# A change to a kernel

A Trainium2 kernel in raw Bass. Each change is traced through the code before it is run; then its result is given, and at the end why.

## The inputs

From the reference program:

~~~python
D_MODEL = 1024
BATCH = 1
SEQ = 256
DEPTH = 2
GRID_W = 64
CTX_LEN = 256
HEAD_DIM = 64
A_HEADS = 8
A_KV_HEADS = 2
A_GROUP = A_HEADS // A_KV_HEADS
B_HEADS = 4
C_GROUPS = 4
C_GROUP_DIM = 64
C_WIDTH = C_GROUPS * C_GROUP_DIM
POOL_WINDOWS = (2, 4, 8, 16)
NA_WIN_ROWS = 8
NA_WIN_COLS = 16
Q_BLOCK = 128
ROPE_THETA = 10000.0
AXIS_ROPE_DIM = HEAD_DIM // 2
N_BRANCHES = 3
D_FF = 2816
N_EXPERTS = 8
TOP_K = 2
D_FF_EXPERT = 3584
N_DENSE_LAYERS = (DEPTH + 1) // 2
N_MOE_LAYERS = DEPTH // 2
EPS = 1e-6
A_Q = A_HEADS * HEAD_DIM
A_KV = A_KV_HEADS * HEAD_DIM
B_W = B_HEADS * HEAD_DIM
IN_SPLITS = (A_Q, A_KV, A_KV, B_W, B_W, B_W, C_WIDTH, N_BRANCHES * D_MODEL)
IN_COLS = sum(IN_SPLITS)
kernel_name = "hybrid_parallel_gqa_natten_pool_moe_diffusion"
_drawn_inputs = setup_inputs
def setup_inputs(seed: int = 0) -> dict:
    key = jax.random.key(seed)
    ks = jax.random.split(key, 32)
    f32 = jnp.float32
    D = D_MODEL
    def nrm(k, shape, scale):
        return jax.random.normal(k, shape, f32) * scale
    return {
        "x": nrm(ks[0], (BATCH, SEQ, D), 1.0),
        "c": nrm(ks[1], (BATCH, D), 1.0),
        "ctx": nrm(ks[2], (BATCH, CTX_LEN, D), 1.0),
        "c_ctx": nrm(ks[3], (D,), 1.0),
        "w_mod": nrm(ks[4], (DEPTH, D, 6 * D), 0.5 * D ** -0.5),
        "b_mod": nrm(ks[5], (DEPTH, 6 * D), 0.02),
        "norm1_g": 1.0 + nrm(ks[6], (DEPTH, D), 0.02),
        "norm2_g": 1.0 + nrm(ks[7], (DEPTH, D), 0.02),
        "w_in": nrm(ks[8], (DEPTH, D, IN_COLS), D ** -0.5),
        "q_norm_g": 1.0 + nrm(ks[9], (DEPTH, HEAD_DIM), 0.02),
        "k_norm_g": 1.0 + nrm(ks[10], (DEPTH, HEAD_DIM), 0.02),
        "na_rel_bias": nrm(ks[11], (DEPTH, B_HEADS, 2 * NA_WIN_ROWS - 1, 2 * NA_WIN_COLS - 1), 0.5),
        "pool_w": nrm(ks[12], (DEPTH, C_GROUPS, C_GROUP_DIM, C_GROUP_DIM), C_GROUP_DIM ** -0.5),
        "pool_scale": 1.0 + nrm(ks[13], (DEPTH, C_WIDTH), 0.1),
        "w_branch_a": nrm(ks[14], (DEPTH, A_Q, D), A_Q ** -0.5),
        "w_branch_b": nrm(ks[15], (DEPTH, B_W, D), B_W ** -0.5),
        "w_branch_c": nrm(ks[16], (DEPTH, C_WIDTH, D), C_WIDTH ** -0.5),
        "w_out": nrm(ks[17], (DEPTH, D, D), D ** -0.5),
        "ffn_w1": nrm(ks[18], (N_DENSE_LAYERS, D, D_FF), D ** -0.5),
        "ffn_w3": nrm(ks[19], (N_DENSE_LAYERS, D, D_FF), D ** -0.5),
        "ffn_w2": nrm(ks[20], (N_DENSE_LAYERS, D_FF, D), D_FF ** -0.5),
        "router_w": nrm(ks[21], (N_MOE_LAYERS, D, N_EXPERTS), D ** -0.5),
        "router_b": nrm(ks[22], (N_MOE_LAYERS, N_EXPERTS), 0.01),
        "moe_w1": nrm(ks[23], (N_MOE_LAYERS, N_EXPERTS, D, D_FF_EXPERT), D ** -0.5),
        "moe_w3": nrm(ks[24], (N_MOE_LAYERS, N_EXPERTS, D, D_FF_EXPERT), D ** -0.5),
        "moe_w2": nrm(ks[25], (N_MOE_LAYERS, N_EXPERTS, D_FF_EXPERT, D), D_FF_EXPERT ** -0.5),
        "final_g": 1.0 + nrm(ks[26], (D,), 0.02),
    }
def setup_inputs(seed=0):
    import zlib
    import numpy as np
    out = dict(_drawn_inputs(seed))
    spreads = {}
    factors = {'norm1_g': 7.039,
     'norm2_g': 3.814,
     'q_norm_g': 8.0,
     'k_norm_g': 8.0,
     'na_rel_bias': 5.724,
     'router_b': 4.63,
     'final_g': 2.79}
    for name, (base, spread) in spreads.items():
        noise = np.random.default_rng([zlib.crc32(name.encode()), seed]).standard_normal(out[name].shape)
        drawn = base * np.exp(spread * noise) if base else spread * noise
        out[name] = __import__('jax').numpy.asarray(drawn.astype(out[name].dtype))
    for name, factor in factors.items():
        out[name] = (out[name] * factor).astype(out[name].dtype)
    return out
~~~

## The kernel

This version passes the check below. Parts that the changes do not touch are left out, as marked.

~~~python
from contextlib import ExitStack
import numpy as np
import concourse.bass as bass
from concourse import mybir
F32 = mybir.dt.float32
F32R = mybir.dt.float32r
I32 = mybir.dt.int32
ALU = mybir.AluOpType
ACT = mybir.ActivationFunctionType
AX = mybir.AxisListType.X
P = 128
D = 1024
DC = D // P
S = 256
T = 2 * S
CTX, LAT = 0, 1
DEPTH = 2
HD = 64
# ... lines 19 to 22 left out
PART_CHUNKS = (8, 8, 6)
# ... lines 24 to 41 left out
N_CONST = _at
# ... lines 43 to 59 left out
def attention_steps(layer):
    return [(p, t) for p, (_, _, stream) in enumerate(attention_pairs(layer))
# ... lines 62 to 73 left out
def schedule():
# ... lines 75 to 81 left out
    def norm(key):
        fills.append(("stat", key))
        if key == (0, 2):
            slabs.extend([("w1", 0, 0), ("w3", 0, 0)])
# ... lines 86 to 92 left out
    for layer in range(DEPTH):
# ... lines 94 to 129 left out
        if layer == 0:
            for part, n in enumerate(PART_CHUNKS):
                for s in range(n // 2):
                    if (part, s) != (0, 0):
                        slabs.extend([("w1", part, s), ("w3", part, s)])
                    fills.extend([("w1", part, s, 0), ("w1", part, s, 1), ("w3", part, s, 0), ("w3", part, s, 1)])
# ... lines 136 to 138 left out
    fills.extend(("logit", t) for t in range(2))
    fills.extend(("turn", i) for i in range(3))
    fills.append(("prefix",))
# ... lines 142 to 155 stand in the diff
    kind = slab[0]
    if kind == "mod":
        return ("mod", slab[1] // 2)
    if kind == "in":
        _, layer, s = slab
        if s >= W_IN_GATE:
            b, j = divmod(s - W_IN_GATE, 4)
# ... lines 163 to 168 left out
    if kind in ("w1", "w3"):
# ... lines 170 to 191 left out
def build(nc, a):
    with ExitStack() as ctx:
        base = -(-nc.sbuf_base // 32) * 32
        def at(name, kb, shape, dt=F32):
            return nc.alloc_sbuf_tensor_at(name, shape, dt, offset=base + -(-int(kb * 1024) // 32) * 32)
# ... lines 197 to 223 left out
        XT = at("XT", 116, [P, DC, T])
        H_HI = at("H_HI", 132, [P, DC, T], F32R)
        H = at("H", 132, [P, DC, T])
        BIAS = at("BIAS", 148, [P, 2, 4, S])
        POOL = at("POOL", 156, [P, 2, 4, S])
        PR = at("PR", 164, [P, 2, 2, T])
# ... lines 230 to 236 stand in the diff
        PW = at("PW", 188, [P, 2, P])
        CONST = at("CONST", 189, [P, N_CONST])
        VEC = at("VEC", 195, [P, N_VEC])
# ... lines 240 to 277 left out
        def const(name, p0=0, p1=P):
            lo, hi = CONST_COLS[name]
            return CONST[p0:p1, lo:hi]
# ... lines 281 to 283 left out
        ident, ones, eps = const("ident"), const("ones"), const("eps")
        MOD = [small["mod0"], small["mod1"]]
        def mod_vec(layer, part, chunk, stream):
            col = (part * DC + chunk) * 2 + (1 - stream)
            return MOD[layer][:, col:col + 1]
# ... lines 289 to 294 stand in the diff
        start_in = [sem(f"start_in{i}") for i in MOD_AT_START]
        side_in = [sem(f"side_in{i}") for i in range(2)]
# ... lines 297 to 307 left out
        sq_ready = {k: sem(f"sq_ready{i}") for i, k in enumerate(norms)}
# ... lines 309 to 334 left out
        last_turn, htok_act, htok_dve = sem("last_turn"), sem("htok_act"), sem("htok_dve")
        weights_turned, scatter_ready = sem("weights_turned"), sem("scatter_ready")
        moe_hi_ready, moe_lo_ready = sem("moe_hi_ready"), sem("moe_lo_ready")
# ... lines 338 to 355 left out
        def wait_parts(eng, key):
            eng.wait_ge(lo_pool, SPLITS[key] + 1)
            if key in SHARED:
                eng.wait_ge(lo_dve, SHARED.index(key) + 1)
# ... lines 360 to 366 left out
        def dve_cols(key):
            if key == ("in", 0, 1):
                return 3 * SLAB // 4
            return SLAB // 2 if key in SHARED else 0
        def slab_size(key):
            return PART_CHUNKS[key[1]] * 256 if key[0] == "w2" else SLAB
# ... lines 373 to 385 left out
        def stream_low_part(eng, engine, k, done):
            eng.wait_ge(moe_hi_ready, k + 1)
            wait_stream_slab(eng, k)
            n = k % MOE_SPLIT
            engine.tensor_tensor(moe_lo[n][:], moe_slab[k % MOE_RING][:], moe_hi[n][:].bitcast(F32), ALU.subtract)\
                .then_inc(done, 1)
# ... lines 392 to 425 left out
        def _(sp):
            def slab_source(key):
# ... lines 428 to 436 left out
                _, part, i = key
# ... lines 438 to 465 left out
            sp.dma_start(XT[:].rearrange("p k n -> p (k n)"), a["xt"]).then_inc(x_in, 16)
            sp.dma_start(CONST[:], a["consts"]).then_inc(consts_in, 16)
# ... lines 468 to 496 left out
            def wait_split(k, i):
                sp.wait_ge(moe_lo_ready, i * N_EXPERT_SLABS + k + 1)
# ... lines 499 to 513 left out
            for k in range(MOE_RING, len(STREAM)):
                sp.wait_ge(moe_lo_ready, k - MOE_RING + 1)
# ... lines 516 to 534 left out
        def _(pool):
            lo_of = iter(SPLITS)
            def next_low_part():
                key = next(lo_of)
                low_part(pool, nc.gpsimd, key, dve_cols(key), slab_size(key), lo_pool)
# ... lines 540 to 548 left out
            for _ in range(2):
                next_low_part()
# ... lines 551 to 553 left out
            for _ in range(2, W_IN_GATE + 2):
                next_low_part()
            wait_full(pool, ("poolw", 0, 1))
            small_loads(1)
            for _ in range(W_IN_GATE + 2, W_IN_GATE + 20):
                next_low_part()
            for _ in range(2):
                next_low_part()
            h_low_parts((0, 2))
            q = 0
            for part, n in enumerate(PART_CHUNKS):
                for s in range(n // 2):
                    next_low_part()
                    for m in range(2):
                        pool.wait_ge(hid_hi_ready, q + 1)
                        nc.gpsimd.tensor_tensor(HID_LO[:, 2 * s + m, :], HID[:, q % 4, :],
                                                HID_HI[:, 2 * s + m, :].bitcast(F32), ALU.subtract)\
# ... lines 571 to 580 stand in the diff
            assert next(lo_of, None) is None
            def final(again):
                pool.wait_ge(final_rrms, again + 1)
# ... lines 584 to 589 left out
        def _(pe):
# ... lines 591 to 595 left out
            def filled(ins, key):
                ins.then_inc(full[FILLS[key] % BANKS], 1)
# ... lines 598 to 604 left out
            mm = nc.tensor.matmul
            def piece(parts, *at):
                return [t[at] for t in parts]
            def products(out, lhs, rhs, start, stop):
                if len(lhs) == 1:
                    return mm(out, lhs[0], rhs[0], start=start, stop=stop)
                mm(out, lhs[0], rhs[0], start=start, stop=False)
                mm(out, lhs[0], rhs[1], start=False, stop=False)
                return mm(out, lhs[1], rhs[0], start=False, stop=stop)
# ... lines 614 to 618 left out
            def chain(out, pairs):
                last = len(pairs) - 1
                for k, (lhs, rhs) in enumerate(pairs):
                    ins = mm(out, lhs, rhs, start=k == 0, stop=k == last)
                return ins
            def mod(i):
# ... lines 625 to 627 left out
                elif i in OUT_OF_RING:
# ... lines 629 to 633 left out
                for k in range(DC):
                    for n in range(2):
                        q = 2 * n + k % 2
                        ins = mm(out[32 * q:32 * q + 32, 0:256], small["cond"][:, 32 * k:32 * k + 32], w[n][:, k, :],
                                 start=k < 2, stop=k >= DC - 2)
                filled(ins, ("mod", i))
            def turned_mod(g):
# ... lines 641 to 643 left out
                for q in range(2):
                    wait_taken(pe, ("mod", 2 * g + q))
                    for m in range(2):
                        row = 512 * (g % 2) + 256 * q + P * m
# ... lines 648 to 656 stand in the diff
                filled(ins, ("stat", key))
                out = turned[0]
                pe.wait_ge(rrms_ready[key], 1)
                for t in range(tiles):
# ... lines 661 to 666 stand in the diff
                h = (H_HI, H_LO)
                def by_feature(name, w, m, c0, c1):
                    out = fill(("in", layer, name))
# ... lines 670 to 672 left out
                    filled(ins, ("in", layer, name))
                def by_token(name, w, tiles, c0, c1):
# ... lines 675 to 679 left out
                    filled(ins, ("in", layer, name))
# ... lines 681 to 684 left out
                for k in range(DC):
                    pe.wait_ge(h_lo_ready[layer, 1], k + 1)
                    for name, w, m, out in outs:
                        ins = products(out[:, 0:hi - lo], piece(w, ALL, k, slice(P * m, P * m + P)),
                                       piece(h, ALL, k, slice(lo, hi)), k == 0, k == DC - 1)
                        if k == DC - 1:
                            filled(ins, ("in", layer, name))
# ... lines 692 to 715 left out
            def qk_stat(layer):
                tq = 4 if layer == 0 else 2
                out = fill(("qkstat", layer))
                for j in range(5):
                    pe.wait_ge(qk_sq[layer], j + 1)
                    for t in range(tq if j < 4 else 4):
                        col = 2 * (j * tq + t)
                        ins = mm(out[:, col:col + 2], QK_SQ[:, j, P * t:P * t + P], const("blk2"),
                                 start=True, stop=True)
                filled(ins, ("qkstat", layer))
            def k_bcast(layer):
# ... lines 727 to 729 left out
                for t in range(4):
                    col = 2 * (4 * tq + t)
                    for g in range(2):
                        ins = mm(out[HD * g:HD * g + HD, P * t:P * t + P],
                                 small["qkr"][:, col + g:col + g + 1].to_broadcast([P, HD]), ident,
                                 start=True, stop=True)
                filled(ins, ("kb", layer))
            def rope(layer, chunks):
                for j in chunks:
# ... lines 739 to 744 left out
                    ins = mm(out[:, 0:S], const("perm"), QK[:, j, c:c + S], start=True, stop=True)
                    filled(ins, ("rope", layer, j))
# ... lines 747 to 750 left out
            def attention(layer):
                pairs, steps = attention_pairs(layer), attention_steps(layer)
                c_lat = lat_col(layer)
                def scores(n):
# ... lines 755 to 758 left out
                    q, keys, _ = place(branch, j)
# ... lines 760 to 766 left out
                    half = [slice(HD * g, HD * g + HD) for g in range(2)]
# ... lines 768 to 779 left out
                def turn(n):
                    stream = pairs[steps[n][0]][2]
                    for g in range(2):
                        pe.wait_ge(p_ready[layer], 2 * n + g + 1)
                        if n:
                            pe.wait_ge(turned_out[layer], 2 * n + g - 1)
                        for t in range(4):
                            if stream == LAT:
                                src = P * t
                            else:
                                kt, qt = divmod(t, 2)
                                src = S * qt + P * kt
                            ins = nc.tensor.transpose(turned[g][:, P * t:P * t + P], PR[:, n % 2, g, src:src + P], ident)
                        ins.then_inc(turned_full[layer], 1)
                def values(p, n):
                    branch, j, stream = pairs[p]
                    cols = place(branch, j)[2]
# ... lines 797 to 841 left out
            def merge(layer):
                lo, hi = x_range(layer)
                nq = hi - lo
                for j in range(4):
# ... lines 846 to 856 left out
                    for b in range(3):
                        for m in range(2):
                            key = ("proj", layer, j, b, m)
                            out = fill(key)
                            filled(split_chain(out[:, 0:nq], [
                                ([t[:, k, P * m:P * m + P] for t in w], [t[:, k, 0:nq] for t in (Y_HI, Y_LO)])
                                for k in BRANCH_CHUNKS[b]]), key)
            def out_proj(layer):
# ... lines 865 to 874 left out
                for k in range(DC - 2, DC):
                    pe.wait_ge(m_lo_ready[layer], k + 1)
                    for m in range(2):
                        ins = out_products(outs[m], w, m, k)
                        if k == DC - 1:
                            filled(ins, ("out", layer, 0, m))
                for j in range(1, 4):
                    w = slab(("out", layer, j))
                    for m in range(2):
# ... lines 884 to 886 left out
                        filled(ins, ("out", layer, j, m))
            def feed_forward():
                done = 0
                for part, n in enumerate(PART_CHUNKS):
                    for s in range(n // 2):
                        for name in ("w1", "w3"):
                            w = slab((name, part, s))
                            keys = [(name, part, s, m) for m in range(2)]
                            if (name, part, s) == ("w1", 0, 0):
                                outs = [fill(key) for key in keys]
                                for k in range(DC):
                                    pe.wait_ge(h_lo_ready[0, 2], k + 1)
                                    for m in range(2):
                                        ins = products(outs[m][:], [t[:, k, P * m:P * m + P] for t in w],
                                                       [t[:, k, :] for t in (H_HI, H_LO)], k == 0, k == DC - 1)
                                        if k == DC - 1:
                                            filled(ins, keys[m])
                                continue
                            for m, key in enumerate(keys):
                                out = fill(key)
                                filled(split_chain(out[:], [
# ... lines 908 to 920 left out
                    for k in range(n - 2, n):
                        pe.wait_ge(hid_lo_ready, done - n + k + 1)
                        for m in range(2):
                            ins = products(outs[m][:], [t[:, k, P * m:P * m + P] for t in w],
                                           [t[:, k, :] for t in (HID_HI, HID_LO)], False, k == n - 1)
                            if k == n - 1:
                                filled(ins, ("down", part, 0, m))
                    for j in range(1, 4):
                        w = down_weights(j)
                        for m in range(2):
                            key = ("down", part, j, m)
                            out = fill(key)
                            filled(split_chain(out[:], [
                                ([t[:, k, P * m:P * m + P] for t in w], [t[:, k, :] for t in (HID_HI, HID_LO)])
                                for k in range(n)]), key)
            def route():
                logits = [fill(("logit", t)) for t in range(2)]
                tokens = [fill(("turn", i)) for i in range(3)] + [turned[1]]
                for k in range(DC):
                    pe.wait_ge(h_ready[1, 2], k + 1)
                    lo = VEC_COLS["rw"][0] + N_EXPERTS * k
                    for t in range(2):
                        ins = mm(logits[t][:, 0:N_EXPERTS], H[:, k, S + P * t:S + P * t + P],
# ... lines 944 to 949 stand in the diff
                        ins = nc.tensor.transpose(tokens[i][:, P * c:P * c + P], H[:, k, S + P * t:S + P * t + P], ident)
                        if c == 3 and i < 3:
                            filled(ins, ("turn", i))
# ... lines 953 to 958 stand in the diff
                mm(out[:, 8:16], const("before"), SEL[:, 1, :], start=False, stop=True)
                mm(out[:, 16:24], ones, SEL[:, 0, :], start=True, stop=False)
                filled(mm(out[:, 16:24], ones, SEL[:, 1, :], start=False, stop=True), ("prefix",))
            def gather(n, tokens=(None, None)):
                pe.wait_ge(onehot_ready, n + 1)
                for b in range(2):
                    if tokens[b] is not None:
                        pe.wait_ge(tokens[b], 2)
                    for c in range(4):
                        for t in range(2):
                            ins = mm(gath[b][:, SLOTS * c:SLOTS * c + SLOTS],
# ... lines 970 to 972 left out
            def turn_weights(made):
                pe.wait_ge(weighted_ready, made)
                for t in range(2):
                    ins = nc.tensor.transpose(wt_bank[0:SLOTS, P * t:P * t + P], WEIGHTED[:, t, :], ident)
                ins.then_inc(weights_turned, 1)
            def up_half(n, half, w, he, wait_he):
                for kk in range(4):
                    k = 4 * half + kk
                    if wait_he is not None:
                        pe.wait_ge(he_lo_ready, wait_he + half)
# ... lines 983 to 985 left out
            def turn_hidden(n, made):
                pe.wait_ge(gt_ready, made)
                for m in range(2):
                    ins = nc.tensor.transpose(ge_bank[:, SLOTS * m:SLOTS * m + SLOTS],
                                              GT[:, n % 2, P * m:P * m + P], ident[0:SLOTS, 0:SLOTS])
                ins.then_inc(ge_turned, 1)
            def down_group(n, w, made):
                g = n % GROUPS
                pe.wait_ge(ge_lo_ready, made)
                for k in range(2):
                    for half in range(2):
                        ins = products(down[half][0:SLOTS, :], (GE_HI[:, n % 2, k, :], GE_LO[:, n % 2, k, :]),
                                       [t[:, 2 * k + half, :] for t in w],
                                       g == 0 and k == 0, g == GROUPS - 1 and k == 1)
                ins.then_inc(slab_used, 1)
            def scatter_quarter(n, out):
                for c in range(2):
                    col = P * (2 * n + c)
                    ins = mm(out[:, S * c:S * c + S], YTOK[:, col:col + P], SCATTER[:],
                             start=True, stop=True)
                ins.then_inc(scattered, 1)
            def stream():
                def parts(key):
                    k = STREAM_AT[key]
                    pe.wait_ge(moe_lo_ready, k + 1)
# ... lines 1011 to 1019 left out
                for n in range(STEPS):
                    e, g = divmod(n, GROUPS)
# ... lines 1022 to 1042 left out
            def expert(e, i, again):
                gather(i)
                turn_weights(i + 1)
                def parts(key):
                    k = EXPERT_AT[key]
                    pe.wait_ge(moe_lo_ready, i * N_EXPERT_SLABS + k + 1)
# ... lines 1049 to 1071 left out
            mod(1)
            turned_mod(0)
            norm((0, 1), 0, T)
# ... lines 1075 to 1080 stand in the diff
                in_proj(layer)
                attention(layer)
                pooling(layer)
                merge(layer)
                out_proj(layer)
                if layer == 0:
                    norm((0, 2), 0, T)
                    feed_forward()
# ... lines 1089 to 1094 stand in the diff
            gather(0, (htok_act, htok_dve))
            stream()
            def skip():
# ... lines 1098 to 1100 left out
            def final(again):
                for c in range(DC):
                    pe.wait_ge(sqf_ready, DC * again + c + 1)
                    ins = mm(up[0][:, 0:S], ones, SQF[:, c, :], start=c == 0, stop=c == DC - 1)
# ... lines 1105 to 1109 left out
        def _(act):
            af = nc.scalar.activation
            hi_of = iter(SPLITS)
            def high_part():
                key = next(hi_of)
                act.wait_ge(slab_in[SLABS[key] % RING], 16 * (SLABS[key] // RING + 1))
                if place_before(key):
                    wait_full(act, last_fill(place_before(key)))
                elif key == ("w1", 0, 0):
# ... lines 1119 to 1125 stand in the diff
                raw, hi = (t[:].rearrange("p k n -> p (k n)")[:, 0:slab_size(key)]
                           for t in (ring[SLABS[key] % RING], w_hi[SPLIT_PLACE[key]]))
                af(hi, raw, ACT.Copy).then_inc(hi_ready, 1)
            def squares(key, lo, hi, chunks, src_ready):
                for c in chunks:
# ... lines 1131 to 1137 stand in the diff
                wait_full(act, ("stat", key))
                tiles = (hi - lo) // P
                af(small["rms"][:, 0:tiles], acc(("stat", key))[:, 0:tiles], ACT.Sqrt, scale=1.0 / D, bias=eps)\
                    .then_inc(freed(("stat", key)), 1)
                if key == (0, 1):
                    high_part()
                    high_part()
# ... lines 1145 to 1152 left out
                def h_rounded(c):
                    act.wait_ge(h_ready[key], 2 * (c + 1))
                    af(H_HI[:, c, :], H_NEW[:, c % 4, :], ACT.Copy).then_inc(h_hi_ready[key], 1)
                for c in range(DC):
# ... lines 1157 to 1159 left out
                    dst = H_NEW[:, c % 4, :] if key != (1, 2) else H[:, c, :]
                    for n, stream in enumerate((CTX, LAT) if lo == 0 else (LAT,)):
                        col = 2 * c + (1 - stream)
                        af(dst[:, S * stream:S * stream + S], TMP[:, c % 2, S * n:S * n + S], ACT.Identity,
# ... lines 1164 to 1171 left out
            def in_proj(layer):
# ... lines 1173 to 1175 left out
                def square(j):
                    wait_taken(act, ("in", layer, ("q", j) if j < 4 else ("k", 0)))
                    n = nq if j < 4 else T
                    af(QK_SQ[:, j, 0:n], QK[:, j, 0:n], ACT.Square).then_inc(qk_sq[layer], 1)
                high_part()
                square(0)
                square(1)
                high_part()
                square(2)
                square(3)
                high_part()
                square(4)
                for m in range(2):
                    key = ("in", layer, ("bq", m))
                    wait_full(act, key)
                    af(BQ[:, m, 0:nq], acc(key)[:, 0:nq], ACT.Copy, scale=HD ** -0.5).then_inc(freed(key), 1)
                high_part()
                wait_full(act, ("qkstat", layer))
                cols = 2 * (4 * tq + 4)
                af(small["qks"][:, 0:cols], acc(("qkstat", layer))[:, 0:cols], ACT.Sqrt, scale=1.0 / HD, bias=eps)\
                    .then_inc(freed(("qkstat", layer)), 1)
                for m in range(2):
                    key = ("in", layer, ("bk", m))
                    wait_full(act, key)
                    af(BK[:, m, :], acc(key)[:], ACT.Copy).then_inc(freed(key), 1)
                high_part()
                for m in range(2):
                    key = ("in", layer, ("bv", m))
                    wait_full(act, key)
                    af(V[:, 2 * m:2 * m + 2, P:384], acc(key)[:].rearrange("p (t n) -> p t n", t=2), ACT.Copy)\
                        .then_inc(freed(key), 1)
                for m in (range(2) if layer == 0 else (1,)):
                    key = ("in", layer, ("u", m))
                    wait_full(act, key)
                    af(U[:, 2 * m:2 * m + 2, :], acc(key)[:].rearrange("p (t n) -> p t n", t=2), ACT.Copy)\
                        .then_inc(freed(key), 1)
            def attention(layer):
# ... lines 1213 to 1229 left out
                def turned_copy(n):
                    p, t = steps[n]
                    for g in range(2):
# ... lines 1233 to 1235 left out
                        if pairs[p][2] == LAT:
                            dst = PT[:, (2 * p + g) % 4, :, P * t:P * t + P]
                            src = turned[g][:].rearrange("p (t n) -> p t n", t=4)
                        else:
                            dst = PT[:, (2 * p + g) % 4, 0:2, :]
                            src = turned[g][:].rearrange("p (t n) -> p t n", t=2)
                        af(dst, src, ACT.Copy).then_inc(turned_out[layer], 1)
                def result(p):
# ... lines 1244 to 1247 left out
                    af(Y[:, chunk, col:col + S], pv_bank[:, 0:S], ACT.Copy).then_inc(y_ready[layer], 1)
# ... lines 1249 to 1262 left out
                for _ in range(2):
                    high_part()
                result(len(pairs) - 1)
            def pooling(layer):
                nq = S * len(streams_of(layer))
                for p in range(2):
                    key = ("pool", layer, p)
                    wait_full(act, key)
                    af(DT[:, p, 0:nq], acc(key)[:, 0:nq], ACT.Copy).then_inc(freed(key), 1)
                for p in range(2):
# ... lines 1273 to 1275 left out
                    af(Y[:, 6 + p, 0:nq], acc(key)[:, 0:nq], ACT.Copy, scale=VEC[:, lo:lo + 1])\
                        .then_inc(freed(key), 1)
            def merge(layer):
# ... lines 1279 to 1282 left out
                for k in range(0, DC, 2):
                    af(Y_HI[:, k:k + 2, 0:nq], Y[:, k:k + 2, 0:nq], ACT.Copy).then_inc(y_hi_ready[layer], 1)
                def m_rounded(j):
                    for m in range(2):
                        wait_taken(act, ("proj", layer, j, 2, m))
                        af(M_HI[:, 2 * j + m, 0:nq], M[:, m, 0:nq], ACT.Copy).then_inc(m_hi_ready[layer], 1)
                for j in range(4):
                    for b in range(3):
                        for m in range(2):
# ... lines 1292 to 1296 left out
                            af(GATE[:, i, 0:nq], acc(key)[:, 0:nq], ACT.Sigmoid).then_inc(freed(key), 1)
                        high_part()
                    if j < 3:
                        high_part()
                        m_rounded(j)
                    else:
                        m_rounded(j)
                        high_part()
            def feed_forward():
                before = None
                q = 0
                for part, n in enumerate(PART_CHUNKS):
                    for s in range(n // 2):
                        for m in range(2):
                            key = ("w1", part, s, m)
# ... lines 1312 to 1314 left out
                            af(SILU[:, m, :], acc(key)[:], ACT.Silu).then_inc(freed(key), 1)
                        before = ("w3", part, s)
                        high_part()
                        for m in range(2):
                            wait_taken(act, before + (m,))
# ... lines 1320 to 1326 stand in the diff
                    act.wait_ge(gathered, 2 * n + b + 1)
                    af(HE_HI[:, he, 4 * b:4 * b + 4, :],
                       gath[b][:, 0:4 * SLOTS].rearrange("p (c n) -> p c n", c=4), ACT.Copy).then_inc(he_ready, 1)
            def scatter_matrix(e):
                act.wait_ge(weights_turned, e + 1)
                af(SCATTER[:], wt_bank[0:SLOTS, 0:S], ACT.Copy).then_inc(scatter_ready, 1)
            def turned_hidden(n, made):
                act.wait_ge(ge_turned, made)
                af(GE_HI[:, n % 2, :, :], ge_bank[:, 0:2 * SLOTS].rearrange("p (m n) -> p m n", m=2), ACT.Copy)\
                    .then_inc(ge_hi_ready, 1)
            def silu(n):
                af(SE[:, n % 2, :], up[n % 2][0:SLOTS, 0:256], ACT.Silu).then_inc(se_ready, 1)
            def half_tokens():
                af(YTOK[:, 512:1024], down[1][0:SLOTS, :], ACT.Copy).then_inc(ytok_act, 1)
            def stream_high(k):
# ... lines 1342 to 1344 left out
                af(moe_hi[k % MOE_SPLIT][:], moe_slab[k % MOE_RING][:], ACT.Copy).then_inc(moe_hi_ready, 1)
            def stream():
# ... lines 1347 to 1349 left out
                for n in range(STEPS):
                    e, g = divmod(n, GROUPS)
# ... lines 1352 to 1375 left out
            def expert(e, i, again):
                def high(key):
# ... lines 1378 to 1381 left out
                    af(moe_hi[k % MOE_SPLIT][:], moe_slab[k % MOE_RING][:], ACT.Copy).then_inc(moe_hi_ready, 1)
# ... lines 1383 to 1405 left out
            af(small["cond"][:].rearrange("p (k n) -> p k n", n=32)[:, :, 0:2],
# ... lines 1407 to 1409 left out
            for layer in L:
# ... lines 1411 to 1419 left out
                high_part()
                squares((layer, 2), lo, hi, range(2, 4), out_added)
                high_part()
                if layer == 0:
                    high_part()
                squares((layer, 2), lo, hi, range(4, 6), out_added)
                if layer == 0:
                    high_part()
# ... lines 1428 to 1431 left out
                if layer == 0:
                    feed_forward()
                    def down_added(c):
# ... lines 1435 to 1441 stand in the diff
                key = ("turn", t)
                wait_full(act, key)
                af(HTOK[:, t, 0:512], acc(key)[:], ACT.Copy).then_inc(htok_act, 1)
# ... lines 1445 to 1448 left out
            af(EX[:], R1[:], ACT.Exp).then_inc(ex_ready, 1)
# ... lines 1450 to 1456 left out
            def final(again):
                for c in range(DC):
                    act.wait_ge(x_added, 4 * N_EXPERTS * PASSES if again else 4 * (N_EXPERTS - 1) + c // 2 + 1)
                    af(SQF[:, c, :], XT[:, c, S:T], ACT.Square).then_inc(sqf_ready, 1)
                lo = VEC_COLS["final"][0]
                for c in LAST_CHUNKS:
                    af(OUT[:, c, :], XT[:, c, S:T], ACT.Copy, scale=VEC[:, lo + c:lo + c + 1])
                act.wait_ge(stat_ready, again + 1)
                af(RMSF[:], up[0][:, 0:S], ACT.Sqrt, scale=1.0 / D, bias=eps).then_inc(final_rms, 1)
            af(RMSF[:, 0:1], eps, ACT.Sqrt)
# ... lines 1467 to 1470 left out
        def _(dve):
# ... lines 1472 to 1481 left out
            def turned_mod(g):
                key = ("turned_mod", g)
                wait_full(dve, key)
                layer, part = divmod(g, 6)
                lo = VEC_COLS["bmod", layer][0] + 8 * part
                for q in range(2):
# ... lines 1488 to 1491 left out
                    ins = v.tensor_tensor(MOD[layer][:, c:c + 8].rearrange("p (s m r) -> p s m r", s=2, m=2),
                                          src, b, ALU.add)
                ins.then_inc(freed(key), 1)
            def scale(layer, w):
# ... lines 1496 to 1499 left out
                v.scalar_tensor_tensor(
                    small[f"scale{w}"][:].rearrange("p (a b) -> p a b", b=2),
                    MOD[layer][:, 16 * part:16 * part + 16].rearrange("p (a b) -> p a b", b=2),
                    1.0, g, ALU.add, ALU.mult).then_inc(scale_ready, 1)
            def norm(key, lo, hi):
# ... lines 1505 to 1512 left out
                for c in range(DC):
                    if key == (0, 1) and c == 2:
                        low_part(dve, v, ("in", 0, 0), 0, dve_cols(("in", 0, 0)), lo_dve)
                        mod(3)
# ... lines 1517 to 1524 stand in the diff
                                    ALU.mult).then_inc(tmp_ready[key], 1)
            def sum_squares(key, lo, hi, c):
                dve.wait_ge(sq_ready[key], c + 1)
# ... lines 1528 to 1542 stand in the diff
                        stream_low_part(dve, v, 0, moe_lo_ready)
                if norm_key:
                    sum_squares(norm_key, *x_range(layer), DC - 1)
            def in_proj(layer):
                lo, hi = x_range(layer)
                if layer == 1:
                    low_half(("in", 1, 2))
                for j in range(5):
# ... lines 1551 to 1554 left out
                    if layer == 1 and j % 2:
                        low_half(("in", 1, 3 + j // 2))
# ... lines 1557 to 1562 left out
            def low_half(key):
                low_part(dve, v, key, 0, dve_cols(key), lo_dve)
            def bias(layer):
                dve.wait_ge(bias_in[layer], 16)
                dve.wait_ge(consts_in, 16)
                for qt in range(2):
                    view = BIAS[:, qt, :, :].rearrange("p h (r c) -> p (h r) c", c=GRID_W)
                    v.tensor_tensor(view, view, const("wmask").unsqueeze(1).to_broadcast([P, 16, GRID_W]), ALU.add)\
                        .then_inc(bias_ready[layer], 1)
            def qk_norm(layer):
                lo, hi = x_range(layer)
                tq = 4 if layer == 0 else 2
                cols = 2 * (4 * tq + 4)
# ... lines 1576 to 1582 left out
                v.reciprocal(small["qkr"][:, 0:cols], small["qks"][:, 0:cols]).then_inc(qk_rrms[layer], 1)
                if layer == 1:
                    low_half(("in", 1, 5))
# ... lines 1586 to 1592 left out
                if layer == 1:
                    low_half(("in", 1, 6))
                wait_taken(dve, ("kb", layer))
                rope(layer, 4)
            def rope(layer, j):
# ... lines 1598 to 1605 left out
                v.tensor_tensor(x, x, small["t1"][:], ALU.add).then_inc(qk_ready[layer], 1)
                dve.wait_ge(qk_ready[layer], j + 1)
            def attention(layer):
# ... lines 1609 to 1612 left out
                def maxima(n):
# ... lines 1614 to 1616 left out
                    for g in range(2):
                        key = ("score", layer, n, g)
                        wait_full(dve, key)
                        if stream == LAT:
                            if branch == "B":
                                link(v.tensor_tensor(acc(key)[:, S:T], acc(key)[:, S:T], BIAS[:, t, 2 * j + g, :], ALU.add))
# ... lines 1623 to 1660 left out
            def merge(layer):
# ... lines 1662 to 1673 left out
                for j in range(4):
# ... lines 1675 to 1677 left out
                    for b in range(3):
                        for m in range(2):
# ... lines 1680 to 1688 left out
                            else:
                                link(v.tensor_tensor(TMP[:, m, 0:nq], g, acc(key)[:, 0:nq], ALU.mult))
                                wait_taken(dve, ("proj", layer, j, b - 1, m))
                                v.tensor_tensor(dst, dst, TMP[:, m, 0:nq], ALU.add).then_inc(freed(key), 1)
# ... lines 1693 to 1726 left out
            def route():
# ... lines 1728 to 1758 left out
                for i in range(2, 4):
                    t = i - 2
                    if t == 0:
                        wait_full(dve, ("turn", i))
                        src = acc(("turn", i))
                    else:
                        dve.wait_ge(last_turn, 1)
# ... lines 1766 to 1768 left out
                    if t == 0:
                        dve.sem_inc(freed(("turn", i)), 1)
# ... lines 1771 to 1814 left out
            def stream():
                def low(key):
                    stream_low_part(dve, v, STREAM_AT[key], moe_lo_ready)
                for n in range(STEPS):
                    e, g = divmod(n, GROUPS)
# ... lines 1820 to 1853 left out
            def expert(e, i, again):
                onehot(e, again)
                weighted(e, again)
                def low(key):
                    moe_low_part(dve, v, EXPERT_AT[key], i, moe_lo_ready)
# ... lines 1859 to 1886 left out
            for layer in L:
# ... lines 1888 to 1896 left out
                scale(layer, 2)
                lo, hi = x_range(layer)
# ... lines 1899 to 1904 stand in the diff
            def skip():
                for s, n in ((onehot_ready, 1), (weighted_ready, 1), (moe_lo_ready, N_EXPERT_SLABS), (he_lo_ready, 2), (gt_ready, GROUPS),
                             (ge_lo_ready, GROUPS), (ytok_dve, 1), (x_added, 4)):
                    dve.sem_inc(s, n)
            def final(again):
# ... lines 1910 to 1913 left out
                for c in range(LAST_CHUNKS[0]):
                    v.scalar_tensor_tensor(OUT[:, c, :], XT[:, c, S:T], VEC[:, lo + c:lo + c + 1], RINVF[:],
# ... lines 1916 to 1918 left out
def constants():
    c = np.zeros((P, N_CONST), np.float32)
    def put(name, value):
        lo, hi = CONST_COLS[name]
        c[:, lo:hi] = value
    put("ident", np.eye(P))
# ... lines 1925 to 1964 left out
def layout(x, c, ctx, c_ctx, w_mod, b_mod, norm1_g, norm2_g, w_in, q_norm_g, k_norm_g, na_rel_bias, pool_w,
# ... lines 1966 to 1969 left out
    cols = (heads[:, None] * HD + np.arange(HD)).reshape(-1)
    w_in = np.concatenate([w_in[:, :, cols], w_in[:, :, 512:]], axis=2)
    a["w_mod"] = np.concatenate([slabs(w) for w in w_mod])
    a["w_in"] = np.concatenate([slabs(w) for w in w_in])
    proj = np.concatenate([w_branch_a[:, cols], w_branch_b, w_branch_c], axis=1)
# ... lines 1975 to 1978 left out
    for part, n in enumerate(PART_CHUNKS):
# ... lines 1980 to 1989 left out
        lo, hi = VEC_COLS[name]
# ... lines 1991 to 2028 left out
~~~

## The check

Each version is built for the chip and then run in the instruction-level simulator with its race detector on. The run must end, and the outputs must be finite and agree with the reference within bounds. A version can fail by a data race, a semaphore race, a deadlock, NaN or inf, wrong values, a read of memory that it has not written, or a refusal by the build. The simulator fills memory that was never written with NaN and refuses most reads of bytes that still belong to an earlier tile. The race detector takes semaphore waits and drains, with what follows from them, as order. Queue order serves between TensorE's matmuls and transposes, except in the row-tile case below; on another engine it does not order a compute instruction's write after an earlier compute instruction's read, whatever the distance. It also counts as data races, when nothing orders them, two engines on one PSUM bank and 32-partition quadrant, reads included; two matmuls from different row tiles of one tiling mode into one bank and quadrant; and two Pool instructions in which different Q7 cores both read or both write the same 16 partitions, the cores being counted from each operand's start partition. A wait on an engine's compute instruction covers its earlier compute instructions. Most reads of SBUF or PSUM bytes last written under another tensor's name are refused, padding included.

## Change 1, to the kernel above

~~~diff
--- before.py
+++ after.py
@@ -142,14 +142,14 @@
     return {k: n for n, k in enumerate(slabs)}, {k: n for n, k in enumerate(fills)}
 SLABS, FILLS = schedule()
 SPLITS = {k: n for n, k in enumerate(k for k in SLABS if is_split(k))}
-OWN_PLACE = {("w1", 0, 0): 2, ("in", 1, 2): 3, ("in", 1, 1): 4}
+OWN_PLACE = {("w1", 0, 0): 2, ("in", 1, 2): 3, ("in", 1, 0): 4}
 IN_TURN = [k for k in SPLITS if k not in OWN_PLACE]
 SPLIT_PLACE = {**{k: n % 2 for n, k in enumerate(IN_TURN)}, **OWN_PLACE}
 def place_before(key):
     if key in OWN_PLACE or IN_TURN.index(key) < 2:
         return None
     return IN_TURN[IN_TURN.index(key) - 2]
-SHARED = [("in", 0, 0), ("in", 0, 1)] + [("in", 1, s) for s in range(1, 19)]
+SHARED = [("in", 0, 0), ("in", 0, 1)] + [("in", 1, s) for s in range(2, 19)]
 SHARED += [(kind, 1, j) for kind in ("proj", "out") for j in range(4)]
 SHARED.sort(key=SPLITS.get)
 def last_fill(slab):
@@ -230,7 +230,7 @@
         PT = at("PT", 172, [P, 4, 4, S])
         QK_SQ = at("QK_SQ", 164, [P, 5, T])
         SQ_SUM = at("SQ_SUM", 176, [P, T])
-        SQ = at("SQ", 180, [P, 2, T])
+        SQ = at("SQ", 180, [P, T])
         TMP = at("TMP", 184, [P, 2, T])
         DT = at("DT", 164, [P, 2, T])
         H_NEW = at("H_NEW", 168, [P, 4, T])
@@ -289,6 +289,7 @@
         bank = [psum(f"bank{i}", [P, 512]) for i in range(BANKS)]
         turned = [psum(f"turned{i}", [P, 512]) for i in range(2)]
         pv_bank = psum("pv_bank", [P, 512])
+        sq_bank = [turned[1], pv_bank]
         consts_in, vecs_in, x_in = sem("consts_in"), sem("vecs_in"), sem("x_in")
         pool_in = [sem(f"pool_in{l}") for l in range(DEPTH)]
         slab_in = [sem(f"slab_in{i}") for i in range(RING)]
@@ -571,10 +572,9 @@
                             .then_inc(hid_lo_ready, 1)
                         q += 1
                     next_low_part()
-                for j in range(4 if part < len(PART_CHUNKS) - 1 else 2):
+                for j in range(4 if part < len(PART_CHUNKS) - 1 else 3):
                     next_low_part()
-            for _ in range(2):
-                next_low_part()
+            next_low_part()
             h_low_parts((1, 1))
             for _ in range(2, 27):
                 next_low_part()
@@ -648,9 +648,15 @@
                         ins = mm(out[:, 8 * q + 4 * m:8 * q + 4 * m + 4], small["modrow"][:, row:row + P], const("fold"),
                                  start=True, stop=True)
                 filled(ins, ("turned_mod", g))
+            def beside(n):
+                for _ in range(n):
+                    mm(pv_bank[:], ident, CONST[:, 0:512], start=True, stop=True)
+            BESIDE = {(0, 1): (0, 4), (0, 2): (2, 6), (1, 1): (3, 4), (1, 2): (1, 1)}
+            BESIDE_ROUTE = (1, 2)
             def norm(key, lo, hi):
                 tiles = (hi - lo) // P
                 out = fill(("stat", key))
+                beside(BESIDE[key][0])
                 pe.wait_ge(sq_summed[key], DC - 1)
                 for t in range(tiles):
                     ins = mm(out[:, t:t + 1], SQ_SUM[:, P * t:P * t + P], ones[:, 0:1], start=True, stop=True)
@@ -661,6 +667,8 @@
                     ins = mm(out[:, P * t:P * t + P], small["rrms"][:, t:t + 1].to_broadcast([P, P]), ident,
                              start=True, stop=True)
                 ins.then_inc(bcast_ready[key], 1)
+                if key != (0, 1):
+                    beside(BESIDE[key][1])
             def in_proj(layer):
                 lo, hi = x_range(layer)
                 ALL = slice(None)
@@ -944,6 +952,7 @@
                                  VEC[:, lo:lo + N_EXPERTS], start=k == 0, stop=k == DC - 1)
                         if k == DC - 1:
                             filled(ins, ("logit", t))
+                for k in range(DC):
                     half, c = divmod(k, 4)
                     for t in range(2):
                         i = 2 * half + t
@@ -953,6 +962,7 @@
                         elif c == 3:
                             ins.then_inc(last_turn, 1)
                 out = fill(("prefix",))
+                beside(BESIDE_ROUTE[0])
                 pe.wait_ge(sel_ready, 1)
                 mm(out[:, 0:8], const("before"), SEL[:, 0, :], start=True, stop=True)
                 mm(out[:, 8:16], ones, SEL[:, 0, :], start=True, stop=False)
@@ -1075,6 +1085,7 @@
             mod(2)
             mod(3)
             turned_mod(1)
+            beside(BESIDE[0, 1][1])
             for layer in L:
                 if layer:
                     norm((layer, 1), 0, T)
@@ -1089,6 +1100,7 @@
                 else:
                     norm((1, 2), S, T)
             route()
+            beside(BESIDE_ROUTE[1])
             for i in range(3):
                 wait_taken(pe, ("turn", i))
             wait_taken(pe, ("prefix",))
@@ -1119,7 +1131,7 @@
                     for b in range(3):
                         for m in range(2):
                             wait_taken(act, ("proj", 0, 3, b, m))
-                elif key == ("in", 1, 1):
+                elif key == ("in", 1, 0):
                     act.wait_ge(hid_lo_ready, FC)
                 elif key == ("in", 1, 2):
                     wait_full(act, ("down", 2, 3, 1))
@@ -1131,7 +1143,7 @@
                     src_ready(c)
                     if c >= 2:
                         act.wait_ge(sq_summed[key], max(1, c - 2))
-                    af(SQ[:, c % 2, 0:hi - lo], XT[:, c, lo:hi], ACT.Square).then_inc(sq_ready[key], 1)
+                    af((sq_bank[c % 2] if c else SQ)[:, 0:hi - lo], XT[:, c, lo:hi], ACT.Square).then_inc(sq_ready[key], 1)
             def norm(key, lo, hi):
                 layer, w = key
                 af(small["sqrt"][:], eps, ACT.Sqrt)
@@ -1320,7 +1332,7 @@
                             af(HID_HI[:, 2 * s + m, :], HID[:, q % 4, :], ACT.Copy).then_inc(hid_hi_ready, 1)
                             q += 1
                         high_part()
-                    for j in range(4 if part < len(PART_CHUNKS) - 1 else 2):
+                    for j in range(4 if part < len(PART_CHUNKS) - 1 else 3):
                         high_part()
             def gathered_out(n, he):
                 for b in range(2):
@@ -1435,7 +1447,6 @@
                         wait_taken(act, ("down", 2, c // 2, c % 2))
                     squares((1, 1), 0, T, range(6), down_added)
                     high_part()
-                    high_part()
                     squares((1, 1), 0, T, range(6, DC), down_added)
             assert next(hi_of, None) is None
             for t in range(2):
@@ -1517,8 +1528,6 @@
                         turned_mod(1)
                         scale(0, 1)
                         low_part(dve, v, ("in", 0, 1), 0, dve_cols(("in", 0, 1)), lo_dve)
-                    if key == (1, 2) and c == 2:
-                        stream_low_part(dve, v, 1, moe_lo_ready)
                     if c >= 2:
                         dve.wait_ge(h_ready[key], streams * (c - 1))
                     v.tensor_tensor(TMP[:, c % 2, 0:hi - lo], XT[:, c, lo:hi], turned[0][:, 0:hi - lo],
@@ -1528,15 +1537,13 @@
                 n = hi - lo
                 if c > 1:
                     dve.wait_ge(sq_summed[key], c - 1)
-                v.tensor_tensor(SQ_SUM[:, 0:n], SQ[:, 0, 0:n] if c == 1 else SQ_SUM[:, 0:n], SQ[:, c % 2, 0:n], ALU.add)\
+                v.tensor_tensor(SQ_SUM[:, 0:n], SQ[:, 0:n] if c == 1 else SQ_SUM[:, 0:n], sq_bank[c % 2][:, 0:n], ALU.add)\
                     .then_inc(sq_summed[key], 1)
             def residuals(layer, part, keys, norm_key):
                 for c, key in enumerate(keys):
                     residual(layer, part, key, c)
                     if norm_key and c >= 2:
                         sum_squares(norm_key, *x_range(layer), c - 1)
-                    if norm_key == (1, 1) and c == 6:
-                        low_half(("in", 1, 1))
                     if norm_key == (1, 2) and c in (1, 3):
                         low_half(("out", 1, 2 + c // 2))
                     if norm_key == (1, 2) and c == 6:
@@ -1899,6 +1906,7 @@
                 norm((layer, 2), lo, hi)
                 if layer == 0:
                     feed_forward()
+            stream_low_part(dve, v, 1, moe_lo_ready)
             route()
             gathered_out(0, 0)
             most = stream()
~~~

### Trace

1. The hunks in order.
- `OWN_PLACE` swaps `("in",1,1)` for `("in",1,0)` at place 4, and `SHARED` loses `("in",1,1)`. This touches split places and the `lo_dve` counts.
- `SQ` shrinks from `[P, 2, T]` to `[P, T]`.
- `sq_bank = [turned[1], pv_bank]` is a new alias of two PSUM banks.
- Pool and ACT take 3 parts rather than 2 in the `j` loop of the last of `PART_CHUNKS`, and one fewer later.
- `beside(n)` is new: n TensorE matmuls into `pv_bank[:]`. It is called in `norm` before the `sq_summed` wait and after the broadcast, after `turned_mod(1)`, and in and after `route`.
- In `route` the transposes get their own `for k` loop.
- ACT's place wait is renamed to `("in",1,0)`, and its squares go to `sq_bank[c % 2]` unless c is 0.
- DVE's `stream_low_part(1)` moves to just before `route`, its sums read `sq_bank`, and `low_half(("in",1,1))` is gone.

2. Part counts. The last group on Pool was 2 + 2 = 4 and is 3 + 1 = 4. On ACT it was 2 plus two `high_part()` calls, and is 3 plus one. The totals agree, so the iterators stay exhausted at the asserts. In `SHARED` one key goes and so does its one `low_half`; `dve_cols(("in",1,1))` becomes 0, so Pool does the whole slab. `wait_parts` takes `SHARED.index(key) + 1`, which shifts by the same one. The counts close.

3. Could the earlier third `high_part()` hang? If it is `("in",1,0)`, it waits `hid_lo_ready` at `FC`. PART_CHUNKS sums to 22, and Pool makes those 22 increments in its s loops from `HID_HI` parts that ACT wrote before this point. No later ACT instruction is needed for them. If it is another slab, it waits on a fill by PE, and the order of the slabs is in left-out lines. Nothing printed forms a cycle.

4. Operand legality. `SQ_SUM` at c = 1 is `SQ` (SBUF) plus `sq_bank[1]` (PSUM); at c ≥ 2 it is `SQ_SUM` (SBUF) plus one bank. The Trainium skill's PSUM page allows VectorE one tensor input from PSUM, so this holds. ACT writes fp32 to PSUM, at most 512 columns, which is one 2 KiB bank. `CONST[:, 0:512]` lies in the 6 KiB from 189 to 195, and a 512-column fp32 output fills one bank. `SQ` at c = 0 is written by ACT before DVE's c = 1 sum, which waits `sq_ready` at 2.

5. Reuse within the two square banks. c = 1, 3, 5, 7 use `pv_bank`; c = 2, 4, 6 use `turned[1]`. ACT's square 3 waits `sq_summed` at max(1, 1) = 1, which is the sum of c = 1, the previous reader of `pv_bank`. Square 4 waits 2, the sum of c = 2. Square 7 waits 5, the sum of c = 5. Between ACT and DVE the same bank is therefore never held by both.

6. Who else touches `pv_bank` while squares are in it? `norm` on PE now runs:
`out = fill(("stat", key))`, `beside(BESIDE[key][0])`, `pe.wait_ge(sq_summed[key], DC - 1)`.
For (0,1) the first count is 0, so nothing is issued. For (0,2) it is 2, for (1,1) 3, for (1,2) 1. These matmuls stand before the wait that shows the seventh sum is done, and `beside` itself has no wait and no `then_inc`.

7. The trip for key (0,2). PE ends `out_proj(0)` with `filled(ins, ("out", layer, j, m))` at j = 3, m = 1, then calls `norm((0, 2), 0, T)`. The full of `("out",0,3,1)` lets DVE add residual chunk 7, after which ACT's `src_ready(7)` passes and ACT writes `pv_bank[:, 0:512]`. That square follows the last `out` matmul. The two `beside` matmuls also follow it, on PE's own queue. Neither follows the other by any printed semaphore. The sum of c = 7 then reads `pv_bank` on DVE, equally unordered with `beside`.

8. Does `fill(("stat",(0,2)))` close it? Its body is left out, but a fill can only wait for an earlier fill's bank to be taken. That bank's earlier tenant could at most be `("out",0,3,1)`, taken by DVE's residual 7. Square 7 is issued by ACT after that residual, so even this strongest wait leaves square 7 and the sum of c = 7 after or alongside `beside`. Could ACT wait for `beside` instead? Its conditions are `src_ready(c)` and `sq_summed`, and neither is incremented by PE after the `beside` matmuls. The stat matmul's `filled` comes later, but it needs `sq_summed` at 7 first, so it cannot order square 7 after `beside`. The question stays open in the code and becomes a finding: a TensorE write and a ScalarE write, then a VectorE read, of the same bank with nothing between them.

9. Effect. The check counts two engines on one PSUM bank and quadrant as a race, and the PSUM page calls the same meeting a collision. Here the bytes overlap as well: `beside` covers all 512 columns and 128 partitions, while the squares use 512 columns for (0,2). If a matmul lands between square 7 and its sum, the sum would take constants in place of squares, so wrong values are possible too, but the unordered pair exists on every schedule. The pair recurs for (1,1) with 3 matmuls after `("down",2,3,1)`, and for (1,2) with 1.

10. The other `beside` calls. After the broadcast, PE has already waited for `sq_summed` at 7, so the squares are consumed. The next squares of (1,1) follow the down projections on PE through their fulls, so those calls are ordered with the squares. The 4 after `turned_mod(1)` come after norm (0,1) the same way. In and after `route`, the counts 1 and 2 come after norm (1,2).

11. `turned[1]` as a square bank. In `route`, `tokens` includes `turned[1]`, and PE writes it after `norm((1, 2), S, T)` waited for all the sums, so that reuse closes. The split `for k` loop keeps each transpose behind the `h_ready` waits of the first loop. `stream_low_part(1)` keeps its place between part 0 and `stream` on DVE's queue.

12. Weighing: the counts, operands and ACT-DVE handover close. The `beside` matmuls ahead of the `sq_summed` wait do not close, and they are certain on every schedule in layer 0's second norm, early in the run. The build has nothing printed to object to. A data race on `pv_bank` is the expected first failure, ahead of wrong sums.

Verdict before the run: it fails with a data race (chance of passing: 5 in 100).

### Result

The version failed with a data race.

~~~text
PsumBankConflict: PSUM bank conflict (core 0): PE WRITE(pv_bank) and the earlier Activation WRITE(pv_bank) both use PSUM bank 7, partitions 0-31, and nothing orders them: the earlier instruction is Activation instruction #219 and engine PE is only synchronized with Activation instructions through #216.
Prior Instruction I-16118 : ACT Activation wait:S[sq_summed1]>=3 out=[dt.float32@pv_bank_set:[[512, 128], [1, 512]]] in=[dt.float32@XT_91_set+2560:[[4096, 128], [1, 512]], 0, 1, 0] func=ActivationFunctionType.Square  update:S[sq_ready1]++1
Current Instruction I-4880 :  PE Matmult wait:S[free3]>=28 out=[dt.float32@pv_bank_set:[[512, 128], [1, 512]]] in=[dt.float32@CONST_105_set:[[1447, 128], [1, 512]], dt.float32@CONST_105_set:[[1447, 128], [1, 128]]] start_tensor_calc=True stop_tensor_calc=True tile_size=(128, 128) tile_position=(0, 0) 
~~~

## Trying a fix

Steps 6 to 8 found this fault. The message shows square 5, not 7: `sq_summed1` at 3 and offset 2560 = 5 × 512. PE's `free3` at 28 is the stat fill's wait, which frees the stat bank, not `pv_bank` in PSUM bank 7.

~~~diff
--- before.py
+++ after.py
@@ -649,7 +649,7 @@
                                  start=True, stop=True)
                 filled(ins, ("turned_mod", g))
-            def beside(n):
+            def beside(n, out=pv_bank):
                 for _ in range(n):
-                    mm(pv_bank[:], ident, CONST[:, 0:512], start=True, stop=True)
+                    mm(out[:], ident, CONST[:, 0:512], start=True, stop=True)
             BESIDE = {(0, 1): (0, 4), (0, 2): (2, 6), (1, 1): (3, 4), (1, 2): (1, 1)}
             BESIDE_ROUTE = (1, 2)
@@ -657,5 +657,5 @@
                 tiles = (hi - lo) // P
                 out = fill(("stat", key))
-                beside(BESIDE[key][0])
+                beside(BESIDE[key][0], out)
                 pe.wait_ge(sq_summed[key], DC - 1)
                 for t in range(tiles):
~~~

The early matmuls now write the stat bank, which `fill` has just claimed and which nobody reads before `filled`. The stat matmuls follow in queue order and overwrite the columns ACT reads, with `start=True`. Calls left on `pv_bank` follow the `sq_summed` wait at 7. No count or space changes. The remaining risk is a hidden fault in the moved parts or the square banks, whose order rests partly on left-out lines. Chance of passing: 83 in 100.

The patched version passed the check.

The run confirms the cause and the cure: the early `beside` matmuls keep their place and counts and only their target changes; no wait is added and no overlap visibly given up. It was not run on a chip. "`free3` at 28 is the stat fill's wait" is likely rather than shown, since `fill` is left out; the pass fits it.

## Why change 1 failed

The check's text gives the rule: two engines on one PSUM bank and 32-partition quadrant must be ordered, whatever the columns. Before the change the squares lay in `SQ`, in SBUF, and the printed `norm` wrote nothing to `pv_bank`, so neither half of the pair existed.

A chip could be harmed too, if the two accesses meet: the Trainium skill's PSUM page reports `PSUM_COLLISION` for a TensorE write against a ScalarE write in one bank and quadrant, and says that the colliding ScalarE write is mostly dropped.

The trace in hindsight. The forecast was right. Steps 6 and 7 decided it, and both hold. Step 7 followed square 7, while the message names an earlier square in the same bank, a sibling pair from the same cause.

Step 8 reasoned round the left-out body of `fill`, and the message fits its conclusion that no such wait orders the pair. Step 3 left open the order of the slabs.

To carry over. When a PSUM bank gets a second use, list every access to it, filler matmuls included, and check that any two from different engines in one 32-partition quadrant are ordered, by a wait on either side. A wait that an engine makes just after its write does not put that write after the accesses that the wait covers.
